# A change to a kernel

A Trainium2 kernel in raw Bass. Each change is traced through the code before it is run; then its result is given, and at the end why.

## The inputs

From the reference program:

~~~python
D_MODEL = 1024
BATCH = 1
SEQ = 256
DEPTH = 2
D_MIX = D_MODEL
CONV_W = D_MIX // 4
CONV_K = 31
POOL_W = D_MIX // 4
POOL_WINDOWS = (2, 4, 8, 16)
POOL_G = 4
POOL_GW = POOL_W // POOL_G
HEAD_DIM = 64
ATTN_W = D_MIX // 2
N_HEADS = ATTN_W // HEAD_DIM
IDX_HEADS = 4
IDX_DIM = 64
TOPK_MAX = 256
Q_BLOCK = 128
ROPE_THETA = 10000.0
PLE_DIM = 256
EPS = 1e-6
SPLITS = (CONV_W, CONV_W, CONV_W,
          POOL_W, POOL_W,
          ATTN_W, ATTN_W, ATTN_W, ATTN_W,
          IDX_HEADS * IDX_DIM, IDX_DIM, IDX_HEADS)
D_IN = 3 * CONV_W + 2 * POOL_W + 4 * ATTN_W + IDX_HEADS * IDX_DIM + IDX_DIM + IDX_HEADS
CTX_LEN = 256
GRID_W = 64
NEG_INF = -1e30
GLA_HEADS = 6
GLA_DK = 32
GLA_DV = 64
GLA_LOWRANK = 16
GLA_TAU = 16.0
GLA_CHUNK = 16
ROPE_BASE = 10000.0
SC_WIDTH = 256
SC_GROUPS = 4
NA_HEADS = 6
NA_DH = 64
NA_WIN_ROWS = 8
NA_WIN_COLS = 16
FFN_DIM = 2816
GLA_QK = GLA_HEADS * GLA_DK
GLA_V = GLA_HEADS * GLA_DV
NA_W = NA_HEADS * NA_DH
_drawn_inputs = setup_inputs
def setup_inputs(seed=0):
    out = dict(first_inputs(seed))
    for name, value in second_inputs(seed + 1).items():
        if name != "x":
            out[name + "_2"] = value
    return out
def setup_inputs(seed=0):
    import zlib
    import numpy as np
    out = dict(_drawn_inputs(seed))
    spreads = {}
    factors = {'conv_dw_b': 4.73,
     'conv_ln_b': 8.0,
     'conv_pw_b': 5.814,
     'pool_b': 6.271,
     'gla_wg2_fw_2': 2.916,
     'gla_bg_fw_2': 8.0,
     'gla_wg2_bw_2': 2.872,
     'gla_bg_bw_2': 8.0,
     'gla_norm_g_2': 6.386,
     'sc_conv_b_2': 8.0,
     'na_rpb_2': 64.0,
     'ffn_conv_b_2': 7.119,
     'norm_ffn_g_2': 2.962}
    for name, (base, spread) in spreads.items():
        noise = np.random.default_rng([zlib.crc32(name.encode()), seed]).standard_normal(out[name].shape)
        drawn = base * np.exp(spread * noise) if base else spread * noise
        out[name] = __import__('jax').numpy.asarray(drawn.astype(out[name].dtype))
    for name, factor in factors.items():
        out[name] = (out[name] * factor).astype(out[name].dtype)
    return out
~~~

## The kernel

This version passes the check below. Parts that the changes do not touch are left out, as marked.

~~~python
from contextlib import ExitStack
import numpy as np
import concourse.bass as bass
from concourse import mybir
F32 = mybir.dt.float32
F32R = mybir.dt.float32r
ALU = mybir.AluOpType
ACT = mybir.ActivationFunctionType
AX_X = mybir.AxisListType.X
P = 128
T = 256
TC = 512
TT = T // P
NTOK = TC // P
D = 1024
KS = D // P
DEPTH = 2
# ... lines 18 to 46 left out
GH, GDK, GDV = 6, 32, 64
# ... lines 48 to 50 left out
CH = 32
# ... lines 52 to 60 left out
def param_columns():
    cols, at = {}, 0
# ... lines 63 to 80 left out
ROW_TILES = 12
# ... lines 82 to 88 left out
RAW, SPL, AHEAD = 4, 3, 2
# ... lines 90 to 135 left out
def layout(names):
    out, at = {}, 0
# ... lines 138 to 145 left out
def build(nc, ws, prm, crep, cc, c1, c2, xt, ptin, mat1, wgp, nab, out):
    with ExitStack() as ctx:
        sems = {}
        def S(name):
            if name not in sems:
                sems[name] = ctx.enter_context(nc.semaphore(name))
            return sems[name]
        def sb(stack, name, shape, dt=F32):
            return stack.enter_context(nc.sbuf_tensor(name, shape, dt))
        X = sb(ctx, "X", [P, KS, TC])
        NHI = sb(ctx, "NHI", [P, KS, TC], F32R)
        NLO = sb(ctx, "NLO", [P, KS, TC], F32R)
        RAWB = sb(ctx, "RAWB", [P, RAW, UNIT])
        WHI = sb(ctx, "WHI", [P, SPL, UNIT], F32R)
        WLO = sb(ctx, "WLO", [P, SPL, UNIT], F32R)
        CST = sb(ctx, "CST", [P, NCC])
        PRM = sb(ctx, "PRM", [P, NPC])
        MOD = sb(ctx, "MOD", [P, DEPTH, 48, 2])
        GM = sb(ctx, "GM", [P, KS, 2])
        CV2 = sb(ctx, "CV2", [P, KS, 40])
# ... lines 166 to 171 stand in the diff
        def prm_col(name, i=0, n=1):
            a = PC[name] + i
            return PRM[:, a:a + n]
# ... lines 175 to 245 left out
        TB2 = sb(st, "TB2", [P, KS, TC])
# ... lines 247 to 255 left out
        bank = [ctx.enter_context(nc.psum_tensor(f"bank{i}", [P, 512], F32)) for i in range(8)]
# ... lines 257 to 281 left out
        def keys(j, c, nt):
            if j == 0:
                at, w = CH * (c * (c + 1) // 2), CH * (c + 1)
            elif j == 1:
                at, w = 320 + (0, 128, 256, 320)[c], (128, 128, 64, 32)[c]
            else:
                at, w = 672 + c * P, P
# ... lines 289 to 300 left out
        def state(kind, j, h):
            if j == 2:
                at = 1536 + P * kind + GDV * (h - 4)
            else:
                at = (512 * j if kind < 2 else 1024 + T * j) + T * (kind % 2) + GDV * h
# ... lines 306 to 310 left out
            def nth(self, name, k=1):
                self.seen[name] = self.seen.get(name, 0) + k
                return self.seen[name]
# ... lines 314 to 321 left out
        def ends_pair(it, uc=False):
# ... lines 323 to 326 left out
        def _(sp):
            def load_x(k):
                sp.dma_start(X[:, 2 * k:2 * k + 2, 0:T], xt[:, 2 * k:2 * k + 2, 0:T]).then_inc(S(f"ld_x{k}"), 16)
            load_x(0)
            for u in range(NU):
# ... lines 332 to 335 left out
                if u >= RAW:
# ... lines 337 to 341 left out
                    elif NATIVE[w]:
                        sp.wait_ge(S("unit_done"), w + 1)
# ... lines 344 to 347 left out
            for k in range(0, KS, 2):
                sp.wait_ge(S("x_new"), KS * (DEPTH + 1) + k + 2)
                sp.dma_start(out[:, k:k + 2, :], X[:, k:k + 2, 0:T]).then_inc(S("stored"), 16)
            sp.wait_ge(S("stored"), 16 * KS // 2)
        @block.gpsimd
        def _(pool):
# ... lines 354 to 358 left out
            for l in range(DEPTH):
# ... lines 360 to 370 left out
                if l == 0:
                    pool.dma_start(X[:, :, T:TC], xt[:, :, T:TC]).then_inc(S("ld_ctx"), 16)
# ... lines 373 to 377 left out
            for l in range(DEPTH):
# ... lines 379 to 409 left out
                if l == 0:
                    pool.wait_ge(S("wo_freed"), KS * DEPTH + 1)
# ... lines 412 to 416 left out
        def _(pe):
            me = Side(pe, "pe")
            held, made = {}, {}
# ... lines 420 to 449 left out
            def fm(slabs, n, rhs, freed, given=None, given_from=0, order=None, b=None):
# ... lines 451 to 455 left out
                for i, s in enumerate(order):
                    if i % 8 == 0:
                        hi, lo = unit()
                    if given is not None and i >= given_from:
                        pe.wait_ge(S(given), me.nth(given))
# ... lines 461 to 465 left out
                    if i % 8 == 7 and i != slabs - 1:
                        ins.then_inc(S("unit_done"), 1)
                ins.then_inc(S("unit_done"), 1)
                read_by(b, freed)
            def native(b, freed):
# ... lines 471 to 478 left out
                ins.then_inc(S("unit_done"), 1)
                read_by(b, freed)
            def fm_side_by_side(tiles, n, rhs, freed, given, order=range(KS), pause=None, between=None):
# ... lines 482 to 488 left out
                for i, s in enumerate(order):
                    if i == pause:
                        between()
                    pe.wait_ge(S(given), me.nth(given))
                    w = slice(s * P, (s + 1) * P)
                    xh, xl = rhs(s)
                    for b, (hi, lo) in zip(bs, ws_):
# ... lines 496 to 499 left out
                        if i == KS - 1:
                            ins.then_inc(S("unit_done"), 1)
                for b in bs:
                    read_by(b, freed)
            def tm(tts, w, given=None, between=None, b0=0):
                for u in range(4):
                    hi, lo = unit()
                    if given is not None and u == 3:
                        pe.wait_ge(S(given), me.nth(given, 2))
                    for i in range(2 * tts):
                        k, t = (i // tts, i % tts) if u < 3 else (i % 2, i // 2)
                        s, c = 2 * u + k, slice(k * w, (k + 1) * w)
                        if given is not None and u < 3 and t == 0:
                            pe.wait_ge(S(given), me.nth(given))
# ... lines 514 to 522 left out
                    ins.then_inc(S("unit_done"), 1)
# ... lines 524 to 527 left out
            def first_values():
                def part(u, units, tokens, given, done):
                    hi, lo = units[u]
                    for i in range(4):
                        k, t = (i // 2, tokens[i % 2]) if u < 3 else (i % 2, tokens[i // 2])
                        s, c = 2 * u + k, slice(k * VW, (k + 1) * VW)
                        if i in (0, 2) and u < 3 or i < 2 and u == 3:
                            pe.wait_ge(S(given), me.nth(given))
# ... lines 536 to 545 left out
                    if done:
                        ins.then_inc(S("unit_done"), 1)
                units = {}
# ... lines 549 to 564 left out
            def half_sums(c, sq):
                b, last = 4 + c, sq.shape[1] - 1
# ... lines 567 to 571 left out
                pe.wait_ge(S("sq_ready"), me.nth("sq_ready"))
# ... lines 573 to 579 left out
            def half_spread(c):
                b = 4 + c
                pe.wait_ge(S("r_tok"), me.nth("r_tok"))
# ... lines 583 to 586 left out
                ins.then_inc(S("r_spread"), 1)
                if c == 1:
                    held[4] = held[5] = (S("t_ready"), me.nth("t_ready", 2 * KS))
            def last_tile_by_halves(slabs, rhs, sq, spread_at):
                units, b0 = [], me.next_tile()
                for c in range(2):
# ... lines 593 to 596 left out
                    for s in range(slabs):
# ... lines 598 to 608 left out
                        if c == 1 and s % 8 == 7 and s != slabs - 1:
                            ins.then_inc(S("unit_done"), 1)
                    ins.then_inc(S("lat_made" if c == 0 else "unit_done"), 1)
# ... lines 612 to 614 left out
            def pair_by_halves():
# ... lines 616 to 621 left out
                for i, (s, c) in enumerate(HALF_ORDER):
# ... lines 623 to 626 left out
                    given = ("l_split", "x_split")[c]
                    pe.wait_ge(S(given), me.nth(given))
                    w, at = slice(s * P, (s + 1) * P), slice(c * T, (c + 1) * T)
                    for b, (hi, lo) in tiles:
# ... lines 631 to 634 left out
                        if (s, c) == HALF_ORDER[-1]:
                            ins.then_inc(S("unit_done"), 1)
                for b, _ in tiles:
                    read_by(b, "up_freed")
            def values_by_halves():
                def part(u, c, done, between=None):
                    hi, lo = units[u]
                    given = ("l_split", "x_split")[c]
                    for i in range(4):
# ... lines 644 to 647 left out
                        if i in (0, 2) and u < 3 or i < 2 and u == 3:
                            pe.wait_ge(S(given), me.nth(given))
# ... lines 650 to 658 left out
                    if done:
                        ins.then_inc(S("unit_done"), 1)
                units = {}
# ... lines 662 to 668 left out
                units[3] = unit()
# ... lines 670 to 681 left out
            def stats_behind(m, n, sq):
# ... lines 683 to 686 left out
                nt, last = n // P, sq.shape[1] - 1
                for k in (0, last):
                    if k == 0:
# ... lines 690 to 697 stand in the diff
                read_by(4, "ms_eps")
            def attention(items, score, p, pt_bank, out, uc=False, between=None):
                n = len(items)
                for i in range(n + 3):
# ... lines 702 to 722 left out
                                ins = nc.tensor.transpose(bank[b][:, c0 + k * P:c0 + (k + 1) * P], p[:, j % 3, e, k * P:(k + 1) * P], cst("ident"))
# ... lines 724 to 727 left out
                    if i >= 3:
# ... lines 729 to 737 left out
                        if ends_pair(it, uc):
                            read_by(b, "o_freed")
            def gathered_sums(sq, done, freed):
                if 4 in held:
                    pe.wait_ge(*held[4])
                for k in range(2):
                    for t in range(TT):
                        ins = nc.tensor.matmul(bank[4][:, 0:TT], sq[:, k, t * P:(t + 1) * P], PICK[:, NTOK - 1 - t:NTOK - 1 - t + TT],
                                               start=(k == 0 and t == 0), stop=(k == 1 and t == TT - 1))
                ins.then_inc(S(done), 1)
                read_by(4, freed)
            def weighted_sums(s):
# ... lines 750 to 752 left out
                pe.wait_ge(S("sq_ready"), me.nth("sq_ready"))
                for k in (s, s + 1):
                    for t in range(TT):
                        ins = nc.tensor.matmul(bank[4][:, 0:2 * TT], Y1[:, k, t * P:(t + 1) * P],
                                               PICK2[:, k, 2 * (TT - 1 - t):2 * (2 * TT - 1 - t)],
                                               start=(k == 0 and t == 0), stop=(k == KS - 1 and t == TT - 1))
# ... lines 759 to 769 stand in the diff
                def beside_values1(u):
                    if u == 1 - l:
                        pe.wait_ge(S("sq_sum"), me.nth("sq_sum", KS // 2 - 1))
                        me.nth("sq_ready", KS // 2)
                        pe.wait_ge(S("ones_set"), 1)
                        gathered_sums(Y1, "ms_ready", "ms_eps")
                    if u == 2 - l:
                        pe.wait_ge(S("ld_cst"), 16)
                        spread_scales("r_tok", "r_spread")
# ... lines 779 to 878 left out
                def channel_mean(b, src, given, freed):
                    pe.wait_ge(S(given), me.nth(given))
# ... lines 881 to 896 left out
                def ple():
                    hi, lo = unit()
                    for j in range(4):
# ... lines 900 to 907 left out
                        ins.then_inc(S("unit_done" if j == 3 else "ple_ready"), 1)
# ... lines 909 to 965 left out
            for l in range(DEPTH):
                uc = l < DEPTH - 1
                n, rhs = (TC, x_all) if uc else (T, x_lat)
                seqs = 2 if uc else 1
# ... lines 970 to 1031 left out
                            ins = nc.tensor.transpose(bank[b][:, k * P:(k + 1) * P], KX[:, j, k * P:(k + 1) * P], cst("ident"))
# ... lines 1033 to 1204 left out
                attention(items2(uc), score2, L2, lambda e: (4 + e, 0), pv2, uc, end_of_gated)
# ... lines 1206 to 1208 left out
                ins.then_inc(S("unit_done"), 1)
                read_by(3, "wo_freed")
                for m in range(KS):
# ... lines 1212 to 1219 stand in the diff
                for m in range(KS - 1 if uc else KS):
                    fm(FT, n, lambda s: (HHI[:, s, 0:n], HLO[:, s, 0:n]), "wo_freed", "hid_split" if m == 0 else None)
                if uc:
# ... lines 1223 to 1225 left out
            spread_scales("r_tok", "r_spread")
        @block.scalar
        def _(act):
            me = Side(act, "act")
            split = 0
            def A(out, in_, func=ACT.Copy, **kw):
                return nc.scalar.activation(out, in_, func, **kw)
            def split_to(n):
                nonlocal split
                while split < min(n, NW):
                    u, k, w = W_AT[split], SPLIT_NO[split], WIDTHS[split]
                    split += 1
                    if NATIVE[split - 1]:
                        continue
                    act.wait_ge(S(f"raw{u % RAW}"), 16 * (u // RAW + 1))
                    if k >= SPL:
                        act.wait_ge(S("unit_done"), SPLIT_W[k - SPL] + 1)
                    A(WHI[:, k % SPL, 0:w], RAWB[:, u % RAW, 0:w]).then_inc(S("hi_ready"), 1)
            def rest(n=1):
                for _ in range(n):
                    me.u += 1
                    split_to(me.u + AHEAD)
            def unit(n=1):
                rest(n)
                act.wait_ge(S("unit_done"), me.u)
            def made_values(j, n):
                if j < n - 1:
                    act.wait_ge(S("v_made"), me.nth("v_made"))
                else:
                    act.wait_ge(S("unit_done"), me.u)
            def shift_hi(l, n, shift, rests=()):
                for s in range(KS):
                    if s in rests:
                        rest()
                    for c in range(n // T):
                        w = slice(c * T, (c + 1) * T)
                        act.wait_ge(S("t_ready"), me.nth("t_ready"))
                        A(NHI[:, s, w], TB2[:, s, w], ACT.Identity, bias=MOD[:, l, shift + s, c:c + 1]).then_inc(S("xh_ready"), 1)
# ... lines 1264 to 1268 left out
                made_rows[0] += 1
                A(ROWS[:], bank[b][:]).then_inc(S("rows_copied"), 1)
            made_rows = [0]
# ... lines 1272 to 1277 stand in the diff
            def shift_by_halves(l, shift, beside_hidden, sq, sq_at, root_at, rests, split_at=None):
                guess(GR[:, 0, 0:TT], GR[:, 2, 0:TT], "ms_eps")
                if -1 in rests:
                    rest()
                for i, (s, c) in enumerate(HALF_ORDER):
                    if i == sq_at:
                        act.wait_ge(S("wo_freed"), me.nth("wo_freed"))
                        A(sq[:, sq.shape[1] - 1, T:TC], X[:, KS - 1, T:TC], ACT.Square).then_inc(S("sq_ready"), 1)
                    if i in rests:
                        rest()
                    if i == split_at:
                        split_to(me.u + 1 + AHEAD)
                    if i == root_at:
                        guess(GR[:, 0, TT:], GR[:, 2, TT:], "ms_eps")
                    act.wait_ge(S("t_ready"), me.nth("t_ready"))
                    A(NHI[:, s, c * T:(c + 1) * T], scaled_half(s, c, beside_hidden), ACT.Identity,
                      bias=MOD[:, l, shift + s, c:c + 1]).then_inc(S("xh_ready"), 1)
# ... lines 1295 to 1306 stand in the diff
                            act.wait_ge(S("sq_used"), 2 * summed[0] + (m - 5) // 2)
                        squares(n, sq, m - 3, min(m - 3, ring - 2))
                    if m >= KS:
                        act.wait_ge(S("wo_freed"), me.nth("wo_freed"))
                        if m == KS and m - 2 >= ring:
# ... lines 1312 to 1317 stand in the diff
                A(NHI[:, s, 0:T], X[:, s, 0:T], ACT.Identity, scale=prm_col(f"norm{l}", s)).then_inc(S("xh_ready"), 1)
            def split_hi(n, src, o, given, slabs=range(KS), first=0):
                for s in slabs:
                    act.wait_ge(S(given), me.nth(given))
                    A(NHI[:, first + s, o:o + n], src[:, s, 0:n]).then_inc(S("xh_ready"), 1)
            def softmax(items, lbuf, ptbuf, stb, scale, done, together, between=None):
                n = len(items)
                for i in range(n + 2):
# ... lines 1326 to 1333 left out
                    if i >= 2:
                        j = i - 2
                        nk = items[j][2]
                        if j >= 2:
                            act.wait_ge(S("pv_done"), me.nth("pv_done"))
                            done(items[j - 2])
# ... lines 1340 to 1343 left out
                            for e in range(2):
                                act.wait_ge(S("pt_ready"), me.nth("pt_ready"))
                                A(ptbuf[:, j % 2, e, 0:nk], bank[4 + e][:, 0:nk]).then_inc(S("pt_freed"), 1)
                for j in (n - 2, n - 1):
# ... lines 1348 to 1353 stand in the diff
                    for k in range(KS // 2):
                        act.wait_ge(S(f"ld_x{k}"), 16)
                        for s in (2 * k, 2 * k + 1):
                            unscaled_hi(l, s)
                        squares(T, Y1, 2 * k, 2 * k)
                        split_to((1, 1, 2, 2)[k])
                rest(2 if l == 0 else 1)
                guess(GR[:, 0, 0:TT], GR[:, 2, 0:TT], "ms_eps")
                if l > 0:
                    rest()
                zb = NZ1 * l
                for s in range(KS):
                    if s in (2, 5, 7):
                        rest()
# ... lines 1368 to 1371 left out
                    if s == 0:
                        act.wait_ge(S("r_spread"), l + 1)
# ... lines 1374 to 1376 left out
                act.wait_ge(S("r_tok"), me.nth("r_tok"))
                for t in range(TT):
                    made_values(t, TT)
                    A(V1[:, t, :], bank[6 + t][:], ACT.Identity, scale=GR[:, 3, t:t + 1]).then_inc(S("v_freed"), 1)
# ... lines 1381 to 1399 left out
                def beside(t):
# ... lines 1401 to 1406 left out
                    if l > 0 and 1 <= t <= 4:
                        A(PL[:, 2 * t - 2:2 * t, :], X[:, 2 * t - 2:2 * t, T:TC], ACT.Square).then_inc(S("csq_ready"), 1)
# ... lines 1409 to 1424 left out
                for t in range(UNDIVIDED, NZ1):
                    if t == NZ1 - 1:
                        act.wait_ge(S("xc_ready"), me.nth("xc_ready"))
                        A(CT[:], CV[:], ACT.Square).then_inc(S("conv_sq"), 1)
# ... lines 1429 to 1484 left out
                def ple(u, tiles):
                    for j in tiles:
                        if j < 3:
                            act.wait_ge(S("ple_ready"), me.nth("ple_ready"))
                        else:
                            act.wait_ge(S("unit_done"), me.u)
# ... lines 1491 to 1508 left out
                for m in range(KS):
                    rest()
                    if m >= 1:
                        act.wait_ge(S("wo_freed"), me.nth("wo_freed"))
                        A(ZH[:, m - 1, :], X[:, m - 1, 0:T]).then_inc(S("xh_ready"), 1)
                act.wait_ge(S("wo_freed"), me.nth("wo_freed"))
                A(ZH[:, KS - 1, :], X[:, KS - 1, 0:T]).then_inc(S("xh_ready"), 1)
# ... lines 1516 to 1536 left out
            for l in range(DEPTH):
                uc = l < DEPTH - 1
                n = TC if uc else T
                seqs = 2 if uc else 1
# ... lines 1541 to 1574 left out
                def cross_exponentials():
                    act.wait_ge(S("ref_ready"), me.nth("ref_ready"))
                    act.wait_ge(S("pads_set"), l + 1)
                    for j, d, r in SETS:
                        for q in range(seqs):
                            near, far = q * T + P * (1 - d), q * T + P * d
                            at = 512 + q * T + P * (1 - d) if j == 2 else j * T + q * P
# ... lines 1582 to 1591 left out
                def key_exponentials(j):
                    act.wait_ge(S("ek_centred"), me.nth("ek_centred"))
                    a, b = ((0, 320), (320, 672), (672, 1184))[j]
                    A(EK[:, a * 2 * seqs:b * 2 * seqs], EK[:, a * 2 * seqs:b * 2 * seqs], ACT.Exp).then_inc(S("ex_ready"), 1)
# ... lines 1596 to 1598 left out
                if l == 0:
                    for s in range(KS):
# ... lines 1601 to 1603 left out
                        A(NHI[:, s, 0:T], TB2[:, s, 0:T], ACT.Identity, bias=MOD[:, l, SH1 + s, 0:1]).then_inc(S("xh_ready"), 1)
# ... lines 1605 to 1621 left out
                rest()
                values(1)
                split_to(me.u + 1 + AHEAD)
                act.wait_ge(S("act_chain"), me.nth("act_chain", 4))
                A(GTA, GTA, ACT.Exp, scale=-1.0).then_inc(S("act_chain"), 1)
                for i in range(NFIRST, NZ2):
                    tile(i)
                    if i == NFIRST:
                        split_to(me.u + 1 + AHEAD)
# ... lines 1631 to 1637 left out
                            A(BG[:, j, :], bank[4 + j][:]).then_inc(S("b_copied"), 1)
                    if i == 8:
                        split_to(me.u + 1 + AHEAD)
                        cross_exponentials()
# ... lines 1642 to 1647 stand in the diff
                        key_exponentials(2)
                    if i == 13:
                        act.wait_ge(S("z_freed"), me.nth("z_freed", 13))
                        A(ZB[:, Z2["r"]:Z2["r"] + 3, 0:n], ZB[:, Z2["r"]:Z2["r"] + 3, 0:n], ACT.Silu).then_inc(S("rsilu_ready"), 1)
                    if i == 14:
                        for j in range(3):
                            act.wait_ge(S("kt_ready"), me.nth("kt_ready"))
                            for a, b in ((0, TC),) if uc else ((0, P), (T, TC)):
# ... lines 1656 to 1658 left out
                for k in range(3):
                    act.wait_ge(S("gpv_done"), me.nth("gpv_done"))
                    A(OM[:, k, 0:n], bank[O_BANK[k]][:, 0:n], ACT.Square).then_inc(S("osq_ready"), 1)
                def end_of_gated(i):
                    if i == 0:
                        guess(GS[:, 0, 0:12 * seqs], GS[:, 2, 0:12 * seqs], "oms_eps")
# ... lines 1665 to 1708 left out
        def _(dve):
# ... lines 1710 to 1712 left out
            def split_to(n):
                nonlocal split
                while split < min(n, NW):
                    u, k, w = W_AT[split], SPLIT_NO[split], WIDTHS[split]
                    split += 1
                    if NATIVE[split - 1]:
                        continue
                    dve.wait_ge(S("hi_ready"), k + 1)
                    V.tensor_tensor(WLO[:, k % SPL, 0:w], RAWB[:, u % RAW, 0:w], WHI[:, k % SPL, 0:w].bitcast(F32),
                                    ALU.subtract).then_inc(S("lo_ready"), 1)
            def rest(n=1):
                for _ in range(n):
                    me.u += 1
                    split_to(me.u + AHEAD)
            def unit(n=1):
                rest(n)
                dve.wait_ge(S("unit_done"), me.u)
            def rsqrt(m, g, t, out, done="dve_chain", beside=None):
                dve.wait_ge(S("rs_guess"), me.nth("rs_guess"))
                for o, last in ((g, "dve_chain"), (out, done)):
# ... lines 1733 to 1738 left out
                    V.scalar_tensor_tensor(o, t, 1.5, g, ALU.add, ALU.mult).then_inc(S(last), 1)
                    dve.wait_ge(S(last), me.nth(last))
            def add_squares(m, n, sq):
                if m < KS - 2:
                    return
                at = min(2 * (m - 5), sq.shape[1] - 2)
                dve.wait_ge(S("sq_ready"), me.nth("sq_ready", 2 if m == KS - 2 else 1))
                if m == KS - 1:
                    dve.wait_ge(S("sq_used"), me.nth("sq_used"))
                V.tensor_tensor(sq[:, 0:2, 0:n], sq[:, 0:2, 0:n], sq[:, at:at + 2, 0:n], ALU.add).then_inc(S("sq_used"), 1)
                if m == KS - 1:
                    dve.wait_ge(S("sq_used"), me.nth("sq_used"))
                    V.tensor_tensor(sq[:, 0, 0:n], sq[:, 0, 0:n], sq[:, 1, 0:n], ALU.add).then_inc(S("dve_chain"), 1)
                    dve.wait_ge(S("dve_chain"), me.nth("dve_chain"))
                    dve.wait_ge(S("sq_ready"), me.nth("sq_ready"))
                    V.tensor_tensor(sq[:, 0, 0:n], sq[:, 0, 0:n], sq[:, sq.shape[1] - 2, 0:n], ALU.add).then_inc(S("sq_gathered"), 1)
                    me.nth("sq_ready")
            def stats(n):
                nt = n // P
                dve.wait_ge(S("ms_ready"), me.nth("ms_ready"))
                V.tensor_scalar(GR[:, 0, 0:nt], bank[4][:, 0:nt], EPS, None, ALU.add).then_inc(S("ms_eps"), 1)
                rsqrt(*(GR[:, i, 0:nt] for i in (0, 2, 1, 3)), "r_tok")
                dve.wait_ge(S("r_spread"), me.nth("r_spread"))
            def gather_squares(k):
                dve.wait_ge(S("sq_ready"), me.nth("sq_ready", 2 if k == 1 else 1))
                V.tensor_tensor(Y1[:, 0:2, :], Y1[:, 0:2, :], Y1[:, 2 * k:2 * k + 2, :], ALU.add).then_inc(S("sq_sum"), 1)
                dve.wait_ge(S("sq_sum"), me.nth("sq_sum"))
            def divide(l, t):
                dve.wait_ge(S("unit_done"), (4 + NZ1 + 2 + 2 * KS) * l + 4 + t + 1)
# ... lines 1768 to 1772 left out
            def split_lo(n, src, o, done, slabs=range(KS)):
                for s in slabs:
                    dve.wait_ge(S("xh_ready"), me.nth("xh_ready"))
                    V.tensor_tensor(NLO[:, s, o:o + n], src[:, s, 0:n], NHI[:, s, o:o + n].bitcast(F32), ALU.subtract).then_inc(S(done), 1)
            def modulation(b, tiles=1):
# ... lines 1778 to 1780 left out
                for i in range(tiles):
                    at = slice(first + 4 * i, first + 4 * i + 4)
                    made = bank[b][:, 0:8 * tiles].rearrange("p (j r c) -> p j r c", j=4, c=2)[:, :, i, :]
# ... lines 1784 to 1786 left out
            def dot():
                k = me.nth("dot") - 1
                u, tile = D_AT[k], DOT_TILES[k // 4]
                l, at = tile // ROW_TILES, 4 * (tile % ROW_TILES) + k % 4
# ... lines 1791 to 1794 left out
                for c in range(DOT_N[k]):
                    if k > 0 or c > 0:
                        dve.wait_ge(S("dot_summed"), me.nth("dot_summed"))
                    V.tensor_tensor_reduce(out=prod[:], in0=RAWB[:, u % RAW, :], in1=rep[:, c, :], scale=1.0,
                                                 scalar=prm_col(f"bada{l}", at), op0=ALU.mult, op1=ALU.add,
                                                 accum_out=MOD[:, l, at, c:c + 1]).then_inc(S("dot_summed"), 1)
            def softmax(items, bias, lbuf, stb, scale, together, between=None):
                n = len(items)
                for i in range(n + 1):
# ... lines 1804 to 1816 left out
                    if i >= 1:
                        k, nk = (i - 1) % 3, items[i - 1][2]
                        dve.wait_ge(S("e_ready"), me.nth("e_ready", 2))
                        V.reciprocal(stb[:, k, 3, :], stb[:, k, 2, :]).then_inc(S("dve_chain"), 1)
                        dve.wait_ge(S("dve_chain"), me.nth("dve_chain"))
                        for e in range(2):
# ... lines 1823 to 1828 stand in the diff
            V.memset(PICK2[:], 0.0).then_inc(S("dve_chain"), 1)
            dve.wait_ge(S("dve_chain"), me.nth("dve_chain"))
            V.memset(PICK2[:, :, 2], 1.0 / D)
            V.memset(UP[:, :, 0:CONV_K - 1], 0.0).then_inc(S("dve_chain"), 1)
            dve.wait_ge(S("dve_chain"), me.nth("dve_chain"))
            for l in range(DEPTH):
                if l == 0:
                    dve.wait_ge(S("ld_gain"), 16)
                    for k in range(KS // 2):
                        for s in (2 * k, 2 * k + 1):
                            unscaled_lo(l, s)
                        split_to((1, 1, 2, 2)[k])
                        if k > 0:
                            gather_squares(k)
                rest(2 if l == 0 else 1)
                dve.wait_ge(S("ms_ready"), me.nth("ms_ready"))
                V.tensor_scalar(GR[:, 0, 0:TT], bank[4][:, 0:TT], EPS, None, ALU.add).then_inc(S("ms_eps"), 1)
                rsqrt(*(GR[:, i, 0:TT] for i in (0, 2, 1, 3)), "r_tok")
                if l > 0:
                    rest()
# ... lines 1849 to 1869 left out
                def rope(g, done):
# ... lines 1871 to 1880 left out
                    V.tensor_tensor(z, z, rt, ALU.add).then_inc(S(done), 1)
                    dve.wait_ge(S(done), me.nth(done))
# ... lines 1883 to 1951 left out
                for t in range(NZ1):
# ... lines 1953 to 1971 left out
                    if l > 0 and t == CTX_SUMS_AT + 1:
                        dve.wait_ge(S("csum_ready"), 1)
                        V.tensor_scalar(GR[:, 0, 0:TT], bank[4][:, 0:TT], EPS, None, ALU.add).then_inc(S("csum_eps"), 1)
# ... lines 1975 to 2031 left out
                if l > 0:
# ... lines 2033 to 2035 left out
                    V.tensor_tensor(GF[:], GM[:, :, 0], prm_col("fin1", 0, KS), ALU.mult).then_inc(S("gf_made"), 1)
                    dve.wait_ge(S("rc_copied"), 1)
                me.tile += KS
                for m in range(KS):
# ... lines 2040 to 2043 left out
                    V.tensor_tensor(X[:, m, 0:T], X[:, m, 0:T], bank[me.next_tile()][:, 0:T], ALU.add).then_inc(S("wo_freed"), 1)
# ... lines 2045 to 2053 left out
                for m in range(KS):
# ... lines 2055 to 2058 left out
                    V.tensor_tensor(X[:, m, 0:T], X[:, m, 0:T], PL[:, m, :], ALU.add).then_inc(S("x_new"), 1)
# ... lines 2060 to 2076 left out
            V.tensor_scalar(GR[:, 0, TT:], sums[:, :, 0], EPS, None, ALU.add).then_inc(S("dve_chain"), 1)
            dve.wait_ge(S("dve_chain"), me.nth("dve_chain"))
            V.scalar_tensor_tensor(GR[:, 0, 0:TT], GR[:, 0, TT:], EPS, sums[:, :, 1], ALU.mult, ALU.add).then_inc(S("ms_eps"), 1)
            rsqrt(*(GR[:, i, :] for i in (0, 2, 1, 3)), "r_tok")
            me.seen["r_spread"] = DEPTH + 1
            dve.wait_ge(S("r_spread"), DEPTH + 1)
            me.seen["t_ready"] = KS * DEPTH
            for s in range(KS + 1):
                if s == 6:
                    rest()
                if s < KS:
                    V.scalar_tensor_tensor(TB2[:, s, 0:T], X[:, s, 0:T], GF[:, s:s + 1], bank[4][:, 0:T],
                                           ALU.mult, ALU.mult).then_inc(S("t_ready"), 1)
                if s >= 1:
                    dve.wait_ge(S("xh_ready"), me.nth("xh_ready"))
                    dve.wait_ge(S("t_ready"), me.nth("t_ready"))
                    V.scalar_tensor_tensor(NLO[:, s - 1, 0:T], TB2[:, s - 1, 0:T], MOD[:, 0, SH1 + s - 1, 0:1],
                                           NHI[:, s - 1, 0:T].bitcast(F32), ALU.add, ALU.subtract).then_inc(S("x_split"), 1)
            for s in range(KS):
                V.scalar_tensor_tensor(X[:, s, 0:T], X[:, s, 0:T], prm_col("fin1", s), bank[4][:, T:TC],
                                       ALU.mult, ALU.mult).then_inc(S("x_new"), 1)
            def modulate(l, n, gain, shift, scale, rests=()):
                seqs = n // T
                V.scalar_tensor_tensor(GM[:, :, 0:seqs], MOD[:, l, scale:scale + KS, 0:seqs], 1.0, bl(prm_col(gain, 0, KS), seqs),
                                       ALU.add, ALU.mult).then_inc(S("dve_chain"), 1)
                dve.wait_ge(S("dve_chain"), me.nth("dve_chain"))
# ... lines 2103 to 2109 stand in the diff
                    dve.wait_ge(S("xh_ready"), me.nth("xh_ready"))
                    dve.wait_ge(S("t_ready"), me.nth("t_ready"))
                    return V.scalar_tensor_tensor(NLO[:, s, w], TB2[:, s, w], MOD[:, l, shift + s, c:c + 1],
                                                  NHI[:, s, w].bitcast(F32), ALU.add, ALU.subtract)
                for s in range(KS + 1):
                    if s in rests:
# ... lines 2116 to 2121 stand in the diff
                        ins.then_inc(S("x_split"), 1)
                    if s < KS and seqs == 2:
                        scaled(s, 1)
            def last_residual(l, gate):
                dve.wait_ge(S("unit_done"), tile_end[0])
                V.scalar_tensor_tensor(X[:, KS - 1, T:TC], bank[6][:, 0:T], MOD[:, l, gate + KS - 1, 1:2], X[:, KS - 1, T:TC],
                                       ALU.mult, ALU.add).then_inc(S("wo_freed"), 1)
            tile_end = [0]
            def modulate_by_halves(l, gain, shift, scale, before, beside_hidden, residual_at, root_at, rests, split_at=None):
                V.scalar_tensor_tensor(GM[:], MOD[:, l, scale:scale + KS, :], 1.0, bl(prm_col(gain, 0, KS), 2),
                                       ALU.add, ALU.mult).then_inc(S("dve_chain"), 1)
                dve.wait_ge(S("dve_chain"), me.nth("dve_chain"))
                me.nth("sq_ready")
                def root(c, beside=None):
                    g = slice(TT * c, TT * (c + 1))
                    dve.wait_ge(S("ms_ready"), me.nth("ms_ready"))
                    V.tensor_scalar(GR[:, 0, g], bank[4 + c][:, 0:TT], EPS, None, ALU.add).then_inc(S("ms_eps"), 1)
                    rsqrt(*(GR[:, i, g] for i in (0, 2, 1, 3)), "r_tok", beside)
                def scaled(i):
                    s, c = HALF_ORDER[i]
                    V.scalar_tensor_tensor(scaled_half(s, c, beside_hidden), X[:, s, c * T:(c + 1) * T], GM[:, s, c:c + 1],
# ... lines 2143 to 2156 left out
                dve.wait_ge(S("wo_freed"), me.nth("wo_freed", KS - 1))
                dve.wait_ge(S("wo_lat"), me.nth("wo_lat"))
                if residual_at == 0:
                    last_residual(*before)
                dve.wait_ge(S("r_spread"), me.nth("r_spread"))
                for i in range(2 * KS + 1):
# ... lines 2163 to 2166 left out
                    if i == split_at:
                        split_to(me.u + 1 + AHEAD)
# ... lines 2169 to 2172 left out
                    if i == KS - 2:
                        low(i - 1)
                        dve.wait_ge(S("r_spread"), me.nth("r_spread"))
                        dve.wait_ge(S("wo_freed"), me.nth("wo_freed"))
# ... lines 2177 to 2182 left out
            def residual(l, n, gate, units, sq, dots=(), halves=False):
                for m in range(KS):
                    if halves and m == KS - 1:
                        rest()
                        add_squares(m, n, sq)
                        tile_end[0] = me.u + units - 1
                        dve.wait_ge(S("lat_made"), me.nth("lat_made"))
# ... lines 2190 to 2206 stand in the diff
            for l in range(DEPTH):
                uc = l < DEPTH - 1
                n = TC if uc else T
                seqs = 2 if uc else 1
                nt = 2 * seqs
                if uc:
                    rest(2)
                else:
                    modulate_by_halves(l, f"nmix{l}", SH1, SC1, (l - 1, G2), True, 3, 4, (-1, 2, 4, 13))
                    rest(2)
# ... lines 2217 to 2298 left out
                def keep_own_heads():
# ... lines 2300 to 2310 left out
                    V.tensor_tensor(SZ[:, 1536:1920].rearrange("p (q v) -> p q v", v=P)[:, kinds, :],
                                    bank[6][:, 0:384].rearrange("p (q v) -> p q v", v=P)[:, kinds, :],
                                    bc(c2v("bd2"), 1 + seqs), ALU.mult).then_inc(S("sz_ready"), 1)
                def masks(i):
# ... lines 2315 to 2325 left out
                    last = across(bank[4][:], 4)
                    V.tensor_tensor(across(two, 2), last[:, :, 0:2, :], mask("maskf", 2), ALU.mult)
                    V.tensor_tensor(across(OM[:, 2, 0:T], 2), last[:, :, 2:4, :], mask("maskb", 2), ALU.mult).then_inc(S("am_read"), 1)
# ... lines 2329 to 2435 left out
                dve.wait_ge(S("wo_freed"), me.nth("wo_freed", KS))
                modulate(l, n, f"nffn{l}", SH2, SC2)
                for p in range(FT + 2):
                    if p < FT:
                        for w in range(2):
# ... lines 2441 to 2443 left out
                            dve.wait_ge(S("unit_done"), me.u)
# ... lines 2445 to 2468 left out
                else:
                    dve.wait_ge(S("wo_freed"), me.nth("wo_freed", KS))
# ... lines 2471 to 2572 left out
def kernel(**inp):
# ... lines 2574 to 2578 left out
    at = 0
# ... lines 2580 to 2668 left out
~~~

## The check

Each version is built for the chip and then run in the instruction-level simulator with its race detector on. The run must end, and the outputs must be finite and agree with the reference within bounds. A version can fail by a data race, a semaphore race, a deadlock, NaN or inf, wrong values, a read of memory that it has not written, or a refusal by the build. The simulator fills memory that was never written with NaN and refuses most reads of bytes that still belong to an earlier tile.

## Change 1, to the kernel above

~~~diff
--- before.py
+++ after.py
@@ -166,6 +166,8 @@
         ROWS = sb(ctx, "ROWS", [P, 512])
         GR = sb(ctx, "GR", [P, 4, 2 * TT])
         PICK = sb(ctx, "PICK", [P, 2 * NTOK - 1])
+        ONEC = sb(ctx, "ONEC", [P, 1])
+        WARM = sb(ctx, "WARM", [P, 1])
         def cst(name):
             a, n = CC[name]
             return CST[:, a:a + n]
@@ -690,8 +692,9 @@
                         pe.wait_ge(S("sq_gathered"), me.nth("sq_gathered"))
                     else:
                         me.nth("sq_ready", KS // 2)
-                        pe.wait_ge(S("sq_ready"), me.nth("sq_ready"))
                     for t in range(nt):
+                        if k > 0 and t % TT == 0:
+                            pe.wait_ge(S("sq_ready"), me.nth("sq_ready"))
                         ins = nc.tensor.matmul(bank[4][:, 0:nt], sq[:, k, t * P:(t + 1) * P], PICK[:, NTOK - 1 - t:NTOK - 1 - t + nt],
                                                start=(k == 0 and t == 0), stop=(k == last and t == nt - 1))
                 ins.then_inc(S("ms_ready"), 1)
@@ -759,11 +762,15 @@
                 if s == KS - 2:
                     ins.then_inc(S("ms_ready"), 1)
                     read_by(4, "ms_eps")
-            def spread_scales(given, done, n=TT):
+            def spread_scales(given, done, n=TT, by_halves=False):
                 pe.wait_ge(S(given), me.nth(given))
                 pe.wait_ge(*held[4])
                 for t in range(n):
-                    ins = nc.tensor.transpose(bank[4][:, t * P:(t + 1) * P], GR[:, 3, t:t + 1].broadcast_to([P, P]), cst("ident"))
+                    b, at = (4 + t // TT, t % TT) if by_halves else (4, t)
+                    if by_halves and t == TT:
+                        ins.then_inc(S(done), 1)
+                        pe.wait_ge(*held[5])
+                    ins = nc.tensor.transpose(bank[b][:, at * P:(at + 1) * P], GR[:, 3, t:t + 1].broadcast_to([P, P]), cst("ident"))
                 ins.then_inc(S(done), 1)
             for l in range(DEPTH):
                 zb = NZ1 * l
@@ -1212,8 +1219,12 @@
                     if m > 0:
                         fm(KS, n, rhs, "wo_freed")
                     stats_behind(m, n, SQ2)
-                spread_scales("r_tok", "r_spread", n // P)
+                spread_scales("r_tok", "r_spread", n // P, uc)
+                if uc:
+                    made["wo_lat"] = made.get("wo_lat", 0) + 1
                 held[4] = (S("t_ready"), me.nth("t_ready", KS * seqs))
+                if uc:
+                    held[5] = held[4]
                 fm_side_by_side(AHEAD, n, rhs, "up_freed", "x_split")
                 for m in range(AHEAD, 2 * FT):
                     fm(KS, n, rhs, "up_freed")
@@ -1272,6 +1283,8 @@
             def guess(m, g, given):
                 act.wait_ge(S(given), me.nth(given))
                 A(g, m, ACT.Abs_reciprocal_sqrt).then_inc(S("rs_guess"), 1)
+            def load_root_table():
+                A(WARM[:], ONEC[:], ACT.Abs_reciprocal_sqrt)
             def squares(n, sq, s, k):
                 A(sq[:, k:k + 2, 0:n], X[:, s:s + 2, 0:n], ACT.Square).then_inc(S("sq_ready"), 1)
             summed = [0]
@@ -1295,12 +1308,18 @@
             def residual(n, units, sq, halves=False):
                 ring = sq.shape[1]
                 for m in range(KS + 2):
-                    if halves and m == KS + 1:
+                    if n == TC and m == KS + 1:
                         act.wait_ge(S("wo_lat"), me.nth("wo_lat"))
                         A(sq[:, ring - 1, 0:T], X[:, KS - 1, 0:T], ACT.Square).then_inc(S("sq_ready"), 1)
+                        if not halves:
+                            act.wait_ge(S("wo_freed"), me.nth("wo_freed"))
+                            A(sq[:, ring - 1, T:TC], X[:, KS - 1, T:TC], ACT.Square).then_inc(S("sq_ready"), 1)
                         continue
-                    if m < KS:
-                        rest(1 if halves and m == KS - 1 else units)
+                    last = m == KS - 1
+                    if m < KS and not (last and units == 1):
+                        rest(1 if halves and last else units)
+                    if last:
+                        load_root_table()
                     if m >= 3 and m % 2 == 1 and m < KS:
                         act.wait_ge(S("wo_freed"), me.nth("wo_freed", 2))
                         if m - 3 >= ring:
@@ -1312,6 +1331,8 @@
                             act.wait_ge(S("sq_used"), 2 * summed[0] + (m - 4) // 2)
                         k = min(KS, ring) - 2 + m - KS
                         A(sq[:, k, 0:n], X[:, m - 2, 0:n], ACT.Square).then_inc(S("sq_ready"), 1)
+                    if m == KS and units == 1:
+                        rest()
                 summed[0] += 1
                 me.tile += KS
             def unscaled_hi(l, s):
@@ -1348,6 +1369,7 @@
                     act.wait_ge(S("pv_done"), me.nth("pv_done"))
                     done(items[j])
             act.dma_start(PRM[:, 0:KS], prm[:, 0:KS]).then_inc(S("ld_gain"), 16)
+            act.wait_ge(S("one_set"), 1)
             act.wait_ge(S("ld_gain"), 16)
             for l in range(DEPTH):
                 if l == 0:
@@ -1642,6 +1664,8 @@
                     if i == 9:
                         query_exponentials()
                     if i == 10:
+                        if not uc:
+                            split_to(me.u + 1 + AHEAD)
                         key_exponentials(0)
                         key_exponentials(1)
                     if i == 11:
@@ -1823,6 +1847,7 @@
                             V.tensor_scalar(lbuf[:, k, e, 0:nk], lbuf[:, k, e, 0:nk], stb[:, k, 3, e:e + 1], None,
                                             ALU.mult).then_inc(S("p_ready"), 1)
                 me.nth("pt_ready", min(3, n) * (1 if together else 2))
+            V.memset(ONEC[:], 1.0).then_inc(S("one_set"), 1)
             V.memset(PICK[:], 0.0).then_inc(S("dve_chain"), 1)
             dve.wait_ge(S("dve_chain"), me.nth("dve_chain"))
             V.memset(PICK[:, NTOK - 1:NTOK], 1.0 / D).then_inc(S("ones_set"), 1)
@@ -2103,7 +2128,7 @@
                 stats(n)
                 def scaled(s, c):
                     w = slice(c * T, (c + 1) * T)
-                    V.scalar_tensor_tensor(TB2[:, s, w], X[:, s, w], GM[:, s, c:c + 1], bank[4][:, w],
+                    V.scalar_tensor_tensor(TB2[:, s, w], X[:, s, w], GM[:, s, c:c + 1], bank[4 + c][:, 0:T],
                                            ALU.mult, ALU.mult).then_inc(S("t_ready"), 1)
                 def low(s, c):
                     w = slice(c * T, (c + 1) * T)
@@ -2116,6 +2141,8 @@
                         rest()
                     if s < KS:
                         scaled(s, 0)
+                    if s == 0 and seqs == 2:
+                        dve.wait_ge(S("r_spread"), me.nth("r_spread"))
                     if s >= 1:
                         for c in range(seqs):
                             ins = low(s - 1, c)
@@ -2190,17 +2217,25 @@
                         V.scalar_tensor_tensor(X[:, m, 0:T], bank[me.next_tile()][:, 0:T], MOD[:, l, gate + m, 0:1], X[:, m, 0:T],
                                                ALU.mult, ALU.add).then_inc(S("wo_lat"), 1)
                         continue
-                    rest(units)
+                    late = m == KS - 1 and units == 1
+                    if not late:
+                        rest(units)
                     for _ in range(dots[m] if dots else 0):
                         dot()
                     add_squares(m, n, sq)
-                    dve.wait_ge(S("unit_done"), me.u)
+                    dve.wait_ge(S("unit_done"), me.u + late)
                     b = bank[me.next_tile()]
                     for c in range(n // T):
                         w = slice(c * T, (c + 1) * T)
                         ins = V.scalar_tensor_tensor(X[:, m, w], b[:, w], MOD[:, l, gate + m, c:c + 1], X[:, m, w],
                                                      ALU.mult, ALU.add)
+                        if n == TC and m == KS - 1 and c == 0:
+                            ins.then_inc(S("wo_lat"), 1)
+                            me.nth("wo_lat")
+                            me.nth("sq_ready")
                     ins.then_inc(S("wo_freed"), 1)
+                    if late:
+                        rest()
             def seq(ap, n):
                 return ap.rearrange("p (s t) -> p s t", t=T)
             dve.wait_ge(S("x_new"), me.nth("x_new", KS * (DEPTH + 1)))
~~~

### Trace

1. The hunks in order.
 - ONEC and WARM: two `[P, 1]` fp32 SBUF tensors.
 - `stats_behind`: the `sq_ready` wait moves into the token loop, once per TT tokens.
 - `spread_scales`: optional split over banks 4 and 5, with two increments of `r_spread`.
 - PE after wo: passes `uc`, bumps `made["wo_lat"]`, sets `held[5]`.
 - ACT `load_root_table`: ONEC to WARM.
 - ACT `residual`: last slab squared in two halves when n == TC; last `rest` moved to m == KS when units == 1.
 - ACT waits `one_set` at its start.
 - ACT adds a `split_to` at i == 10 when not `uc`.
 - DVE sets ONEC.
 - DVE `modulate`: c = 1 reads bank 5, with a second `r_spread` wait.
 - DVE `residual`: `rest` after the last tile, new `wo_lat` increment, extra counts.

2. New buffers. ONEC is written by `V.memset(ONEC[:], 1.0).then_inc(S("one_set"), 1)`, and ACT waits `one_set >= 1` before its layer loops. `one_set` is not the existing `ones_set`, which still comes from the PICK memset. `A(WARM[:], ONEC[:], ...)` is an SBUF-to-SBUF activation with the function `guess` already uses. WARM is never read. Its repeated writes are all on ACT, and between two calls ACT waits on `t_ready` or `wo_freed` values that follow later ACT results. The Trainium skill states that the ScalarE queue is strict FIFO, so the earlier write precedes those. Two `[P, 1]` tensors are small growth.

3. Count of `sq_ready` for wo in l = 0 (n = 512). ACT: m = 3, 5, 7 give three increments, m = 8 gives the fourth (slab 6), and m = 9 gives the fifth (0:T) and sixth (T:TC). PE: `me.nth("sq_ready", KS // 2)` skips four, then t = 0 waits for the fifth and t = 2 for the sixth. Tokens 0 and 1 read columns 0:256, and tokens 2 and 3 read 256:512, so each read follows its half. DVE: m = 6 takes 2, m = 7 takes 1, then 1, then skips 1, and the new `me.nth("sq_ready")` skips the sixth. All three sides end at 6.

4. The same count for n = 256: ACT makes five, because m = 9 falls through to the old code. PE has nt = 2, so it waits only at t = 0: 4 + 1 = 5. DVE has 5 because the new block needs n == TC. For the FFN by halves in l = 0, ACT makes five in `residual` and the sixth in `shift_by_halves`. DVE's halves branch reaches `continue`, and the old `me.nth("sq_ready")` in `modulate_by_halves` supplies its sixth. There is no double count.

5. Does the half square overwrite a slot still being added? The old slot was `min(KS, ring) - 2 + 1`, which equals `ring - 1` for ring up to 8. The guard at `m == KS and m - 2 >= ring` waits for the second `sq_used` on the same engine before m = 9. With ring 8 the slot had no earlier slab in that pass. The guard covers the new writes as it covered the old one.

6. `wo_lat`. DVE increments it on c = 0 of the m = 7 residual when n == TC. ACT waits for 1, then squares X[:, 7, 0:T] while DVE adds into columns T:TC, which are disjoint. ACT next takes `wo_freed`; its waits total 6 + 1 + 1 = 8, matching KS. In the FFN the second increment makes 2: DVE counted the first with `me.nth("wo_lat")`, ACT waited for it, and PE bumps `made` by one before `last_tile_by_halves`. The PE lines that use that number are left out; the printed bump matches the one extra increment. DVE is the only incrementer printed.

7. The delayed `rest`: can PE starve? Let U be me.u after the m = 6 rest. Splits then cover weights up to U + 1. The last wo tile is weight U, so PE has it, and DVE waits `me.u + late` = U + 1, an int. PE's next pair needs U + 1 and U + 2. ACT splits U + 2 at m = 8 after its slab 6 square; its reuse wait is at most `unit_done` U, already reached when `wo_freed` 7 arrived. DVE makes the low part in its late `rest`, waiting for that `hi_ready`.

8. A cycle between the two? DVE at m = 7 waits for the fourth `sq_ready`, which ACT issues before its `rest`. ACT's `rest` needs no later DVE step. ACT then waits `wo_lat`, which DVE issues before its own `rest`. PE's `stats_behind` needs `sq_gathered`, also before it. Nothing waits backwards. For units == 3 the old `rest(1 if halves and last else units)` remains. Total me.u is unchanged on both engines.

9. Dots now run before the late split. Could a dot wait for a raw unit behind U + 2? The wo call and its dots argument are left out, so it cannot be settled; a hang would need a dot unit at least four raw slots past U + 2.

10. `spread_scales` with `uc`: t = 0, 1 write bank 4 columns 0:128 and 128:256. At t = 2 the previous transpose gets `r_spread` + 1, PE waits `held[5]`, then t = 2, 3 fill bank 5 columns 0:256, and the last gets + 1. The skill says matmuls start and complete in program order, so the first increment covers t = 0 too. `transpose` is not accumulated, so the bank split loses nothing.

11. DVE side: `stats` takes the first `r_spread`, `scaled(0, 0)` reads bank 4, then `if s == 0 and seqs == 2` takes the second before `scaled(0, 1)` reads `bank[4 + c][:, 0:T]`. PE writes bank 5 while DVE reads bank 4: different banks, which the skill says do not collide. For n = 256 there is one increment and one wait, and c is only 0. The constant `DEPTH + 1` belongs to the earlier program, before these.

12. Is `held[5]` a valid guard? The attention before wo transposes into bank 4 + e and ACT releases with `pt_freed`; the line recording it is left out (724 to 727), as is the ring of tile banks. After the spread, `held[5] = held[4]` is the sixteenth `t_ready`, after every bank 5 read. A tile placed in bank 5 would wait for it, and DVE reaches it without any PE tile, so no deadlock follows.

13. The i == 10 split in l = 1 goes to weight index me.u + 2 at most. Its slot reuse waits at most `unit_done` = me.u, the tiles already counted, and the raw slot it needs was freed by splits PE has consumed, absent a dot unit there. The same form stands at i == 8. Later `split_to` calls skip what is done.

14. Weighing: every printed count agrees and no printed wait closes a cycle. The riskiest new access is DVE's read of bank 5 in `scaled(s, 1)`; the second `r_spread` wait closes it before, and `held[5] = held[4]` after. Residual risks are the unseen dots, the unseen `held[5]` entry and the unseen order around i == 10. The forecast is a pass.

Verdict before the run: it passes the check (chance of passing: 82 in 100).

### Result

The version passed the check.

## Why change 1 passed

A near version failed with a data race:

~~~text
PsumBankConflict: PSUM bank conflict (core 0): DVE READ(bank4) and the earlier PE WRITE(bank4) both use PSUM bank 4, partitions 0-31, and nothing orders them: the earlier instruction is PE instruction #3281 and engine DVE is only synchronized with PE instructions through #3279.
Prior Instruction I-4959 :  PE Matmult out=[dt.float32@bank4_set+384:[[512, 128], [1, 128]]] in=[dt.float32@CST_set:[[526, 128], [1, 128]], dt.float32@GR_set+15:[[16, 128], [0, 128]]] start_tensor_calc=True stop_tensor_calc=True is_transpose=True tile_size=(128, 128) tile_position=(0, 0)  update:S[r_spread]++1
[cut]
~~~

From that version to this one:

~~~diff
--- before.py
+++ after.py
@@ -767,7 +767,9 @@
                 pe.wait_ge(*held[4])
                 for t in range(n):
-                    ins = nc.tensor.transpose(bank[4][:, t * P:(t + 1) * P], GR[:, 3, t:t + 1].broadcast_to([P, P]), cst("ident"))
-                    if by_halves and t == TT - 1:
+                    b, at = (4 + t // TT, t % TT) if by_halves else (4, t)
+                    if by_halves and t == TT:
                         ins.then_inc(S(done), 1)
+                        pe.wait_ge(*held[5])
+                    ins = nc.tensor.transpose(bank[b][:, at * P:(at + 1) * P], GR[:, 3, t:t + 1].broadcast_to([P, P]), cst("ident"))
                 ins.then_inc(S(done), 1)
             for l in range(DEPTH):
@@ -1222,4 +1224,6 @@
                     made["wo_lat"] = made.get("wo_lat", 0) + 1
                 held[4] = (S("t_ready"), me.nth("t_ready", KS * seqs))
+                if uc:
+                    held[5] = held[4]
                 fm_side_by_side(AHEAD, n, rhs, "up_freed", "x_split")
                 for m in range(AHEAD, 2 * FT):
@@ -2125,5 +2129,5 @@
                 def scaled(s, c):
                     w = slice(c * T, (c + 1) * T)
-                    V.scalar_tensor_tensor(TB2[:, s, w], X[:, s, w], GM[:, s, c:c + 1], bank[4][:, w],
+                    V.scalar_tensor_tensor(TB2[:, s, w], X[:, s, w], GM[:, s, c:c + 1], bank[4 + c][:, 0:T],
                                            ALU.mult, ALU.mult).then_inc(S("t_ready"), 1)
                 def low(s, c):
~~~

The easiest place to break is the early first increment of `r_spread`. After it, DVE starts `scaled(0, 0)`, reading the first half of the spread scales, while PE is still transposing the second half.

The near version kept both halves in one bank: `nc.tensor.transpose(bank[4][:, t * P:(t + 1) * P], ...)` with the increment at `t == TT - 1`. Its message names a DVE read of bank 4 and a PE write at `bank4_set+384`, source `GR_set+15`, so t = 3. DVE was ordered only through PE #3279, and the write was #3281. The columns need not overlap: the message objects to the shared bank and partitions, and the PSUM page likewise says to guard by bank × quadrant, not by address.

Here `b, at = (4 + t // TT, t % TT) if by_halves else (4, t)` sends t = 2, 3 to bank 5, and `scaled` reads `bank[4 + c][:, 0:T]`. The first `r_spread` covers everything in bank 4. The second, awaited under `if s == 0 and seqs == 2`, covers bank 5 before `scaled(0, 1)`. Before the writes stands `pe.wait_ge(*held[5])`; afterwards `held[5] = held[4]` sets the guard at the last of 16 `t_ready`. The simulator pass does not prove chip behaviour.

The trace in hindsight. Step 11 decided it, with step 10: two banks, two increments, and the different-bank rule. Step 9's bound, "a dot unit at least four raw slots past U + 2", holds when the distance is taken from that weight's raw unit, `W_AT[U + 2]`, since U counts weights: RAW is 4, so unit u reuses the slot of u - 4, and a dot on the unit exactly four past would already need that slot freed. Steps 9, 12 and 13 rested partly on left-out lines: the dots, the earlier `held[5]` entry, and the raw slots around i == 10. The result settles these doubts for the simulated run only; it does not show which unseen line closes each.

To carry over. When a PSUM result is signalled in parts so that its reader may start early, check that the parts still being written lie in another bank (or quadrant) than the part being read, and that a wait covers each bank's reads before its reuse.
